# A change to a kernel

A Trainium2 kernel in raw Bass. Each change is traced through the code before it is run; then its result is given, and at the end why.

## The inputs

From the reference program:

~~~python
D_MODEL = 1024
BATCH = 1
SEQ = 512
DEPTH = 2
GRID_W = 64
CTX_LEN = 256
N_Q_HEADS = 8
N_KV_HEADS = 2
GROUP = N_Q_HEADS // N_KV_HEADS
HEAD_DIM = 64
ATTN_WIDTH = N_Q_HEADS * HEAD_DIM
KV_WIDTH = N_KV_HEADS * HEAD_DIM
CONV_WIDTH = D_MODEL - ATTN_WIDTH
IN_WIDTH = ATTN_WIDTH + 2 * KV_WIDTH + 2 * CONV_WIDTH
CONV_KERNEL = 31
CONV_PAD = CONV_KERNEL // 2
WINDOW = 128
BLOCK_Q = 128
SPAN = BLOCK_Q + 2 * WINDOW
D_FF = -(-8 * D_MODEL // (3 * 256)) * 256
ROPE_BASE = 10000.0
ROPE_HALF = HEAD_DIM // 2
ROPE_FREQS = HEAD_DIM // 4
EPS = 1e-6
NEG_INF = -1e30
SCALE = HEAD_DIM ** -0.5
kernel_name = "hybrid_swa_conformer_dit"
_drawn_inputs = setup_inputs
def setup_inputs(seed: int = 0) -> dict:
    key = jax.random.key(seed)
    ks = jax.random.split(key, 20)
    f32 = jnp.float32
    nrm = lambda k, shape, s: jax.random.normal(k, shape, f32) * s
    return {
        "x": nrm(ks[0], (BATCH, SEQ, D_MODEL), 1.0),
        "c": nrm(ks[1], (BATCH, D_MODEL), 1.0),
        "ctx": nrm(ks[2], (BATCH, CTX_LEN, D_MODEL), 1.0),
        "c_ctx": nrm(ks[3], (D_MODEL,), 1.0),
        "w_ada": nrm(ks[4], (DEPTH, D_MODEL, 6 * D_MODEL), D_MODEL ** -0.5),
        "b_ada": nrm(ks[5], (DEPTH, 6 * D_MODEL), 0.02),
        "g_mix": 1.0 + nrm(ks[6], (DEPTH, D_MODEL), 0.05),
        "w_in": nrm(ks[7], (DEPTH, D_MODEL, IN_WIDTH), D_MODEL ** -0.5),
        "attn_sink": nrm(ks[8], (DEPTH, N_Q_HEADS), 1.0),
        "w_dw": nrm(ks[9], (DEPTH, CONV_KERNEL, CONV_WIDTH), CONV_KERNEL ** -0.5),
        "b_dw": nrm(ks[10], (DEPTH, CONV_WIDTH), 0.02),
        "ln_g": 1.0 + nrm(ks[11], (DEPTH, CONV_WIDTH), 0.05),
        "ln_b": nrm(ks[12], (DEPTH, CONV_WIDTH), 0.02),
        "g_attn_out": 1.0 + nrm(ks[13], (DEPTH, ATTN_WIDTH), 0.05),
        "g_conv_out": 1.0 + nrm(ks[14], (DEPTH, CONV_WIDTH), 0.05),
        "w_out": nrm(ks[15], (DEPTH, D_MODEL, D_MODEL), D_MODEL ** -0.5),
        "g_ffn": 1.0 + nrm(ks[16], (DEPTH, D_MODEL), 0.05),
        "w_gate_up": nrm(ks[17], (DEPTH, D_MODEL, 2 * D_FF), D_MODEL ** -0.5),
        "w_down": nrm(ks[18], (DEPTH, D_FF, D_MODEL), D_FF ** -0.5),
        "g_final": 1.0 + nrm(ks[19], (D_MODEL,), 0.05),
    }
def setup_inputs(seed=0):
    import zlib
    import numpy as np
    out = dict(_drawn_inputs(seed))
    spreads = {}
    factors = {'attn_sink': 8.0, 'b_dw': 3.931, 'ln_b': 5.275}
    for name, (base, spread) in spreads.items():
        noise = np.random.default_rng([zlib.crc32(name.encode()), seed]).standard_normal(out[name].shape)
        drawn = base * np.exp(spread * noise) if base else spread * noise
        out[name] = __import__('jax').numpy.asarray(drawn.astype(out[name].dtype))
    for name, factor in factors.items():
        out[name] = (out[name] * factor).astype(out[name].dtype)
    return out
~~~

## The kernel

This version passes the check below. Parts that the changes do not touch are left out, as marked.

~~~python
import math
from contextlib import ExitStack
import numpy as np
import concourse.bass as bass
from concourse import mybir
F32, F32R, BF16 = mybir.dt.float32, mybir.dt.float32r, mybir.dt.bfloat16
ALU, ACT, AX = mybir.AluOpType, mybir.ActivationFunctionType, mybir.AxisListType
P = 128
D = 1024
DT = D // P
DEPTH = 2
N, L = 512, 256
T = N + L
TB, NB, LB = T // P, N // P, L // P
HEADS, KV, HD = 8, 2, 64
GRP = HEADS // KV
AW = HEADS * HD
CW = D - AW
CT = CW // P
TAPS = 31
PAD = TAPS // 2
# ... lines 22 to 33 left out
CC = N + PAD
# ... lines 35 to 81 left out
def hybrid_backbone(nc, xT, params, w_ada, w_conv, w_mix, w_out, w_gu, w_dn0, w_dn1, w_dn2,
                    rope, ident_in, masks_in, out):
    with ExitStack() as ctx:
        def sb(name, shape, dt=F32):
            return ctx.enter_context(nc.sbuf_tensor(name, shape, dt))
        def sem(name):
            return ctx.enter_context(nc.semaphore(name))
        x = sb("x", [P, DT, T])
        raw = [sb(f"raw{j}", [P, DT, P]) for j in range(2)]
        wH = [sb(f"w_high{j}", [P, DT, P], F32R) for j in range(2)]
        wL = [sb(f"w_low{j}", [P, DT, P], F32R) for j in range(2)]
# ... lines 93 to 100 left out
        ssum = sb("ssum", [P, T])
        sq = [sb(f"sq{j}", [P, T]) for j in range(2)]
        tmp = [sb(f"tmp{j}", [P, T]) for j in range(2)]
        act_out = sb("act_out", [P, T])
        rs = sb("inv_root", [P, T])
# ... lines 106 to 117 left out
        ident = sb("ident", [P, P])
        identb = sb("identb", [P, P], BF16)
        maskb = sb("maskb", [P, 2, P], BF16)
        mean_col = sb("mean_col", [P, 2])
        ones = sb("ones", [P, P])
        pick = sb("pick_stream", [P, 2, 32])
        per_tok = sb("per_tok", [P, 2, TB])
        mx = sb("row_max", [P, 4])
        marks = sb("marks", [P, 2])
        nmax = sb("neg_max", [P, 4])
        nsink = sb("nsink", [P, DEPTH, HEADS])
# ... lines 129 to 135 stand in the diff
            with ExitStack() as s:
                z = s.enter_context(nc.sbuf_tensor("z_padded", [P, CT, ZW], F32))
                cv = s.enter_context(nc.sbuf_tensor("conv", [P, CT, T], F32))
                K2 = s.enter_context(nc.sbuf_tensor("k_stacked", [P, KV, 2, T], F32R))
                Q2 = s.enter_context(nc.sbuf_tensor("q_stacked", [P, HEADS, T], F32R))
            with ExitStack() as s:
                conv_high = s.enter_context(nc.sbuf_tensor("conv_high", [P, CT, ZW], F32R))
                conv_low = s.enter_context(nc.sbuf_tensor("conv_low", [P, CT, T], F32R))
                s.enter_context(nc.sbuf_tensor("gap_k_stacked", [P, KV * 2 * T], F32))
                attn_high = s.enter_context(nc.sbuf_tensor("attn_high", [P, CT, T], F32R))
                attn_low = s.enter_context(nc.sbuf_tensor("attn_low", [P, CT, T], F32R))
            with ExitStack() as s:
                s.enter_context(nc.sbuf_tensor("gap_z_conv", [P, CT * (ZW + T)], F32))
                s.enter_context(nc.sbuf_tensor("gap_k", [P, KV * 2 * T + HEADS * T - 2 * SH * RW], F32))
# ... lines 150 to 152 left out
            with ExitStack() as s:
                s.enter_context(nc.sbuf_tensor("gap_conv", [P, CT * (ZW + T)], F32))
                ada_in_u = s.enter_context(nc.sbuf_tensor("ada_in_u", [P, AGW], F32))
            with ExitStack() as s:
                s.enter_context(nc.sbuf_tensor("gap_ff", [P, 2 * max(CHUNKS) * T + 16], F32))
                ada_in_ff = s.enter_context(nc.sbuf_tensor("ada_in_ff", [P, AGW], F32))
            with ExitStack() as s:
                s.enter_context(nc.sbuf_tensor("gap_line", [P, 8], F32))
# ... lines 161 to 168 left out
        with ExitStack() as s:
            prob = s.enter_context(nc.sbuf_tensor("prob", [P, 3, 5 * P], F32))
            V = s.enter_context(nc.sbuf_tensor("v_tokens", [P, TB, KV * HD], F32))
            s.enter_context(nc.sbuf_tensor("gap", [P, CT * HW - 5 * P * 3 - TB * KV * HD], F32))
            aT = s.enter_context(nc.sbuf_tensor("attn_out", [P, CT, T], F32))
            s.enter_context(nc.sbuf_tensor("gap2", [P, CT * (HW - T)], F32))
            PT = s.enter_context(nc.sbuf_tensor("probT", [P, 2, 5, GRP, P], F32))
        bank = ctx.enter_context(nc.psum_tensor("banks", [P, 8, 512], F32))
        wide = bank[:].rearrange("p b n -> p (b n)")
        ADA, SMALL, BC, PTB = 4, 5, 6, 4
        probs = [prob[:, 0, :], prob[:, 1, :], prob[:, 2, :], act_out[:, 0:5 * P]]
        def score_place(u, keys):
            at = 1024 * (u % 2) + (P if len(keys) == 5 else 0)
# ... lines 182 to 190 left out
        w_high, w_low = sem("w_high_ready"), sem("w_low_ready")
        gemm = sem("gemm_tile_done")
        slot_free = [sem(f"slot_read_out{j}") for j in range(2)]
        consts, cond_ok, casts_ok, nsink_ok = sem("constants_set"), sem("cond_ready"), sem("casts_ready"), sem("neg_sink_ready")
# ... lines 195 to 197 left out
        sum_ok, tok_mm, tok_root = sem("feature_sum_ready"), sem("token_mean_done"), sem("token_root_done")
        diag_ok, bc_ok = sem("diagonal_ready"), sem("stat_broadcast_done")
        sq_ok, sq_used = sem("square_ready"), sem("square_added")
        high_ok, h_ok, rs_ok = sem("h_high_ready"), sem("h_tile_ready"), sem("inv_root_ready")
# ... lines 202 to 213 left out
        ln_d, ln_y, ln_s = sem("conv_centred"), sem("conv_scaled"), sem("conv_silu_done")
        conv_sum, conv_hi, conv_lo = sem("conv_sum_ready"), sem("conv_high_ready"), sem("conv_low_ready")
# ... lines 216 to 220 left out
        def col(name, i, layer=0):
# ... lines 222 to 231 left out
        def product(slot, context):
            if context:
                return wide[:, 1024 * slot:1024 * slot + T], lambda ap: ap[:, 0:T]
            return bank[:, 2 * slot:2 * slot + 2, 0:N // 2], lambda ap: ap[:, 0:N].rearrange("p (h n) -> p h n", h=2)
        def gains(layer, which, context, k):
            return [(a, b, gain[:, layer, which, k, v:v + 1]) for a, b, v in streams(context)]
        def normal_from(layer, c):
            return DT if layer == 0 else PLAIN if c == 0 else 0
# ... lines 240 to 250 stand in the diff
                h_index[s] = n
                n += CT if s[1] == "an" else DT
        sq_index, n = {}, 0
        for l in range(DEPTH):
            for s, tiles in [("x", DT)] * (l == 0) + [("cn", CT), ("an", CT), ("oa", DT), ("dn2", DT)]:
                sq_index[l, s] = n
                n += tiles
        groups = [(l, q) for l in range(DEPTH) for q in range(len(queries(l)))]
        group_index = {g: i for i, g in enumerate(groups)}
        ADA_IN = {(0, "u"): 1, (0, "qkv"): 2, (0, "gu0"): 3, (0, "gu1"): 4, (0, "dn1"): 5}
        ON_PE = ("u", "qkv")
# ... lines 262 to 266 left out
        def ada_units(layer, name, block):
# ... lines 268 to 270 left out
            at = (0, 1, 1, 2, 2, 3, 3, 4) if name == "qkv" else [blocks // DT * k for k in range(DT)]
# ... lines 272 to 288 left out
        def _(sp):
# ... lines 290 to 297 left out
            def load_first(j):
                sp.dma_start(raw[j][:].rearrange("p k m -> p (k m)"), w_mix[0, j, 0]).then_inc(raw_in[j], 16)
# ... lines 300 to 310 left out
            for layer in range(DEPTH):
                for name, pairs, ktiles in PHASES:
# ... lines 313 to 319 left out
                    if (layer, name) in ADA_IN:
                        late = []
                        for i in range(pairs):
                            for j in range(2):
                                if base + i > 0:
                                    sp.wait_ge(w_low, 2 * (base + i) + j - 1)
# ... lines 326 to 331 left out
                    else:
                        with sp.Fori(0, pairs) as i:
                            for j in range(2):
                                sp.wait_ge(w_low, i * 2 + (2 * base + j - 1))
# ... lines 336 to 341 left out
        def _(pe):
            mm = nc.tensor.matmul
# ... lines 344 to 351 left out
            def ada_sum(g):
                pe.wait_ge(ada_read, DT * (g - 2))
                for v in range(2):
                    for q in range(4):
                        last = mm(bank[32 * q:32 * q + 32, ADA, :], pick[:, v, :], ada_sums[v][:, 512 * q:512 * q + 512],
                                  start=(v == 0), stop=(v == 1), tile_position=(0, 32 * q))
                last.then_inc(ada_mm, 1)
            def ada_turn(g):
                pe.wait_ge(ada_rowed, g + 1)
                for j in range(4):
# ... lines 362 to 368 stand in the diff
            def stat_tokens(key, blocks):
                sum_ready(key)
                width = mean_col[:, 0:1] if key[1] in ("n1", "n2") else mean_col[:, 1:2]
                for b in range(blocks):
                    last = mm(bank[:, SMALL, b:b + 1], ssum[:, P * b:P * b + P], width, start=True, stop=True)
                last.then_inc(tok_mm, 1)
            def stat_broadcast(key, blocks):
                if key[1] == "mean":
                    sum_ready(key)
                    pe.wait_ge(conv_ok, (CT - 1) * (key[0] + 1))
                    lat, con = ssum[:, 0:N], ssum[:, N:T]
                else:
                    pe.wait_ge(diag_ok, root_index[key] + 1)
                    if key[1] == "cn":
                        pe.wait_ge(a_ok, group_index[key[0], len(queries(key[0])) - 1] + 1)
                    if key[1] == "an":
                        pe.wait_ge(rs_ok, rs_index[key[0], "cn"] + 1)
# ... lines 386 to 390 left out
                last.then_inc(bc_ok, 1)
# ... lines 392 to 405 left out
            def gemm_block(layer, name, i, j, ktiles, rhsH, rhsL, cols, ready=None, after=()):
                pe.wait_ge(w_low, i * 2 + (2 * FIRST[layer, name] + j + 1))
# ... lines 408 to 410 left out
            def conv_tile(layer, k):
# ... lines 412 to 415 left out
                if k == 1:
                    pe.wait_ge(rs_ok, rs_index[layer, "n1"] + 1)
# ... lines 418 to 426 left out
            def last_gu(c):
                layer, name = 1, f"gu{c}"
                key = (layer, "n2")
                plain = normal_from(layer, c)
# ... lines 431 to 471 left out
            def out_phase(layer, name, blocks):
                high, low = (conv_high, conv_low) if name == "ob" else (attn_high, attn_low)
                for t in range(DT):
                    i, j, m = t // 4, t // 2 % 2, t % 2
                    if m == 0:
                        pe.wait_ge(w_low, 2 * (FIRST[layer, name] + i) + j + 1)
# ... lines 478 to 493 left out
            def attention(layer, blocks):
# ... lines 495 to 497 left out
                def scores(n):
# ... lines 499 to 512 left out
                    parts, at = [], first
# ... lines 514 to 526 left out
                def turn(n):
# ... lines 528 to 533 left out
                    for m in range(len(keys)):
                        last = nc.tensor.transpose(wide[:, 512 * PTB + P * m:512 * PTB + P * m + P],
                                                   probs[u % 4][:, P * m:P * m + P], ident[:])
                    last.then_inc(pt_ps, 1)
                def values(q, m):
                    g, b, keys = qs[q]
                    n = group_index[layer, q]
# ... lines 541 to 547 stand in the diff
                        last = mm(bank[HD * odd:HD * odd + HD, BC + n % 2, 0:2 * P], V[:, keys[m], HD * g:HD * g + HD],
                                  PT[:, n % 2, m, 2 * odd:2 * odd + 2, :].rearrange("p h q -> p (h q)"),
                                  start=(m == 0), stop=(m == len(keys) - 1), tile_position=(0, HD * odd))
# ... lines 551 to 553 left out
                gemm_block(layer, "qkv", 2, 1, DT, hH, hL, mod_cols(blocks == TB),
                           after=[(4, lambda: scores(0))])
                if turn_last:
                    ada_turn(ADA_IN[layer, "qkv"])
# ... lines 558 to 566 left out
                for n in range(len(order)):
# ... lines 568 to 570 left out
                    if n >= GRP:
                        q = n // GRP - 1
                        for m in range(len(qs[q][2])):
                            if m * GRP // len(qs[q][2]) == n % GRP:
# ... lines 575 to 585 stand in the diff
                    stat_tokens((0, "n1"), TB)
                elif k == 4:
                    stat_broadcast((0, "n1"), TB)
                else:
                    keep_busy(3)
            pe.wait_ge(const_in, 16)
            ada_turn(0)
            keep_busy(9)
            for layer in range(DEPTH):
# ... lines 595 to 617 left out
                            conv_tile(layer, CONV_AFTER["qkv", 2 * i + j])
                attention(layer, blocks)
                stat_tokens((layer, "cn"), blocks)
# ... lines 621 to 623 left out
                for c, tiles in enumerate(CHUNKS):
                    if layer:
                        last_gu(c)
                    else:
                        phase(layer, f"gu{c}", DT, hH, hL, mod_cols(context), (h_ok, h_index[layer, "n2"]) if c == 0 else None,
# ... lines 629 to 646 stand in the diff
            def square(series, layer, k, src):
                n = sq_index[layer, series] + k
                if n >= 2:
                    act.wait_ge(sq_used, n - 1)
                w = src.shape[-1]
                f(sq[n % 2][:, 0:w], src, ACT.Square).then_inc(sq_ok, 1)
            def root(key, blocks):
                act.wait_ge(tok_mm, root_index[key] + 1)
# ... lines 655 to 662 stand in the diff
                last.then_inc(high_ok, 1)
            def shift_high(layer, shift):
                for at in (N, HW - 2):
                    last = f(hH[:, :, at:at + 2], mod[:, layer, shift * DT:(shift + 1) * DT, :], ACT.Copy)
                last.then_inc(sh_high, 1)
            def ada_rows(g):
# ... lines 669 to 671 left out
                f(ada_row[g], bank[:, ADA, :], ACT.Copy).then_inc(ada_rowed, 1)
# ... lines 673 to 675 left out
            def conv_copy(layer, k, width):
                act.wait_ge(conv_mm, (CT - 1) * layer + k)
                f(cv[:, k, 0:width], wide[:, 512 * BC:512 * BC + width], ACT.Identity, bias=col("b_dw", k, layer))\
                    .then_inc(conv_ok, 1)
            def q_high(layer, t, width):
                head, j = 2 * (ROPE_INDEX[t] - 1), t % 2
                act.wait_ge(r_ok, 5 * layer + ROPE_INDEX[t] + 1)
# ... lines 683 to 698 stand in the diff
                order = [(q, i) for q in range(len(qs)) for i in range(GRP)]
                unit0 = GRP * group_index[layer, 0]
                def exponential(n):
# ... lines 702 to 710 left out
                def prob_turned(n):
# ... lines 712 to 717 left out
                    f(PT[:, group % 2, 0:w, i % 2 * 2 + i // 2, :],
                      wide[:, 512 * PTB:512 * PTB + P * w].rearrange("p (k q) -> p k q", k=w), ACT.Copy).then_inc(pt_ok, 1)
# ... lines 720 to 731 left out
            act.wait_ge(consts, 5)
            f(cond[:, :, 0:2], par[:, OFF["cond"]:OFF["cond"] + 2 * DT].rearrange("p (k v) -> p k v", v=2),
              ACT.Silu).then_inc(cond_ok, 1)
# ... lines 735 to 740 left out
            f(maskb[:].rearrange("p m t -> p (m t)"), act_out[:, 0:2 * P], ACT.Copy).then_inc(casts_ok, 1)
# ... lines 742 to 751 left out
            for layer in range(DEPTH):
# ... lines 753 to 772 left out
                def swish(k):
                    act.wait_ge(ln_y, CT * layer + k + 1)
                    f(cv[:, k, 0:width], z[:, k, 0:width], ACT.Silu, bias=col("ln_b", k, layer),
                      scale=col("ln_g", k, layer)).then_inc(ln_s, 1)
                early = CT - 1 if context else CT
                for t in range(V_TILE):
                    split_high(layer, "qkv", t // 2, t % 2)
                    if t == 1:
                        for k in range(CT):
                            act.wait_ge(ln_d, CT * layer + k + 1)
                            f(cv[:, k, 0:width], z[:, k, 0:width], ACT.Square).then_inc(dev_ok, 1)
# ... lines 784 to 790 stand in the diff
                        q_high(layer, t, width)
                    else:
                        act.wait_ge(r_ok, 5 * layer + 1)
                        for g in range(KV):
                            for half in range(2):
                                last = f(K2[HD * half:HD * half + HD, g, 0, :], tmp[0][HD * g:HD * g + HD, :], ACT.Copy)
# ... lines 797 to 805 left out
                act.wait_ge(slot_free[0], USES[layer, "qkv"] + 3)
# ... lines 807 to 816 left out
                for t in range(DT):
# ... lines 818 to 821 left out
                    if t == 5:
                        for k in range(CT):
                            act.wait_ge(an_ok, CT * layer + k + 1)
                            f(attn_high[:, k, 0:width], aT[:, k, 0:width], ACT.Copy).then_inc(high_ok, 1)
# ... lines 826 to 836 left out
                for c, tiles in enumerate(CHUNKS):
                    gu, dn = f"gu{c}", f"dn{c}"
                    ff = layer * FT + sum(CHUNKS[:c])
                    def gu_pair(i, first=False):
                        split_high(layer, gu, i, 0)
                        act.wait_ge(slot_free[0], i + (USES[layer, gu] + 1))
                        for a, b, v in streams(context):
                            last = f(act_out[:, a:b], tmp[0][:, a:b], ACT.Silu, bias=shifted[:, 0, v:v + 1])
                        last.then_inc(gate_ok, 1)
                        if first and (layer, gu) in SUM_IN:
                            ada_rows(SUM_IN[layer, gu])
                        split_high(layer, gu, i, 1)
                        act.wait_ge(ff_ok, i + (ff + 1))
                        f(ffH[layer][:, i, 0:width], tmp[1][:, 0:width], ACT.Copy).then_inc(ff_high, 1)
                    def normal_high(first, last):
                        for k in range(first, last):
                            act.wait_ge(hn_scaled, k + 1)
                            f(hn_high[:, k, :], hn[:, k % HN_RING, :], ACT.Identity,
                              bias=mod[:, layer, 3 * DT + k, 0:1]).then_inc(hn_hi, 1)
                    def gu_normal(i):
                        split_high(layer, gu, i, 0)
                        f(act_out[:, 0:N], bank[:, 0, 0:N], ACT.Silu).then_inc(slot_free[0], 1)
                        split_high(layer, gu, i, 1)
                        act.wait_ge(slot_free[1], i + (USES[layer, gu] + 1))
                        f(ffH[layer][:, i, 0:N], tmp[1][:, 0:N], ACT.Copy).then_inc(ff_high, 1)
                    if layer == 0:
                        gu_pair(0, first=True)
                        with act.Fori(1, tiles - 1) as i:
                            gu_pair(i)
                        gu_pair(tiles - 1)
                    else:
# ... lines 868 to 874 stand in the diff
                    def dn_pair(i, more=True, first=False):
                        for j in range(2):
                            if more:
                                split_high(layer, dn, i, j)
                            if first and j == 0 and (layer, dn) in SUM_IN:
                                ada_rows(SUM_IN[layer, dn])
                            if c == 2:
                                n, t = sq_index[layer, "dn2"], i * 2 + j
                                act.wait_ge(slot_free[j], i + (USES[layer, dn] + 1))
                                if layer + 1 < DEPTH:
                                    for a, b, v in streams(True):
                                        last = f(hH[:, t, hcols(a, b)], x[:, t, a:b], ACT.Copy,
                                                 scale=gain[:, layer + 1, 0, bass.ds(t, 1), v])
# ... lines 888 to 893 stand in the diff
                        shift_high(layer + 1, 0)
                    if c < 2:
                        dn_pair(0, first=True)
# ... lines 897 to 901 left out
                    dn_pair(PAIRS_OF[dn] - 1, more=(layer, c) != (DEPTH - 1, 2))
            root((DEPTH, "n1"), NB)
        @block.vector
        def _(dve):
            chain = Chain(dve, dve_self)
# ... lines 907 to 916 stand in the diff
                if k:
                    dve.wait_ge(sq_used, n)
                    tt(ssum[:, 0:width], ssum[:, 0:width], sq[n % 2][:, 0:width], ALU.add).then_inc(sq_used, 1)
                else:
                    nc.vector.tensor_copy(ssum[:, 0:width], sq[n % 2][:, 0:width]).then_inc(sq_used, 1)
            def sum_done(series, layer, tiles):
                dve.wait_ge(sq_used, sq_index[layer, series] + tiles)
                nc.vector.tensor_copy(marks[:, 0:1], ssum[:, 0:1]).then_inc(sum_ok, 1)
            def diagonal(key, blocks):
                n = root_index[key] + 1
# ... lines 927 to 944 left out
            def scale_product(slot, context):
                src, like = product(slot, context)
                nc.vector.tensor_copy(shifted[:, slot, :], shift_cols(slot))
                tt(like(tmp[slot]), src, like(rs), ALU.mult).then_inc(slot_free[slot], 1)
# ... lines 949 to 1000 left out
            def attention(layer, width, context):
# ... lines 1002 to 1015 left out
                def add_sink(n):
                    u, c = unit0 + n, (unit0 + n) % 4
                    dve.wait_ge(exp_ok, u + 1)
                    tt(psums[:, c:c + 1], psums[:, c:c + 1], esink[:, c:c + 1], ALU.add).then_inc(sink_ok, 1)
# ... lines 1020 to 1028 left out
                def group_out(q):
                    (g, b, _), n = qs[q], group_index[layer, q]
                    dve.wait_ge(pv_ok, n + 1)
                    nc.vector.tensor_copy(aT[:, 2 * g:2 * g + 2, P * b:P * b + P],
                                          bank[:, BC + n % 2, 0:2 * P].rearrange("p (h q) -> p h q", h=2)).then_inc(a_ok, 1)
# ... lines 1034 to 1036 left out
                ada_after(layer, "qkv")
                for n in range(-3, len(order)):
# ... lines 1039 to 1042 left out
                    if 0 <= n + 2 < len(order):
                        invert(n + 2)
                    if n + 4 < len(order):
# ... lines 1046 to 1059 stand in the diff
                    if n % GRP == 0 and n >= 2 * GRP:
                        group_out(n // GRP - 2)
                group_out(len(qs) - 2)
                group_out(len(qs) - 1)
            def rope_product(layer, t, context):
                dve.wait_ge(gemm, 2 * USES[layer, "qkv"] + t + 1)
                if t == 2:
                    dve.wait_ge(k_low, layer + 1)
                elif t > 2:
                    dve.wait_ge(q_ok, CT * layer + t - 2)
                scale_product(t % 2, context)
            def rope_turn(layer, t, context, parts=(0, 1, 2, 3)):
# ... lines 1072 to 1074 left out
                if 0 in parts:
                    if layer + t:
                        dve.wait_ge(r_ok, 5 * layer + ROPE_INDEX[t])
                    dve.wait_ge(slot_free[j], USES[layer, "qkv"] + t // 2 + 1)
# ... lines 1079 to 1088 left out
                if 3 in parts:
                    tt(r[:, 0:N], r[:, 0:N], rot[:, 0:N], ALU.add).then_inc(r_ok, 1)
            def q_low(layer, t, width, parts=(0, 1)):
# ... lines 1092 to 1095 left out
                if 1 in parts:
                    tt(Q2[0:HD, head + 1, 0:width], tmp[j][HD:P, 0:width], f32(Q2[HD:P, head + 1, 0:width]),
                       ALU.subtract).then_inc(q_ok, 1)
            dve.wait_ge(par_in, 16)
            for layer in range(DEPTH):
                o = layer * LAYER_COLS + OFF["sink"]
                ts(nsink[:, layer, :], par[:, o:o + HEADS], -1.0, None, ALU.mult).then_inc(nsink_ok, 1)
# ... lines 1103 to 1105 left out
            def first_low(j):
                dve.wait_ge(w_high, j + 1)
                tt(wL[j][:], raw[j][:], f32(wH[j][:]), ALU.subtract).then_inc(w_low, 1)
            dve.wait_ge(const_in, 16)
            dve.wait_ge(nsink_ok, DEPTH)
# ... lines 1111 to 1118 left out
            for layer in range(DEPTH):
# ... lines 1120 to 1124 left out
                dve.wait_ge(rs_ok, rs_index[layer, "n1"] + 1)
                def taps(first, last):
                    if first == 0:
                        dve.wait_ge(zpad, layer + 1)
                    for j in range(first, last):
                        for a, b, v in streams(context):
                            at = (CC if v else 0) + j
# ... lines 1132 to 1140 left out
                def u_pair(i):
# ... lines 1142 to 1153 left out
                    for a, b, v in streams(context):
                        at = PAD if a == 0 else CC + PAD
# ... lines 1156 to 1163 left out
                for t in range(V_TILE):
                    if t == 1:
                        dve.wait_ge(bc_ok, stat_index[layer, "mean"] + 1)
                        for k in range(CT):
                            for a, b, _v in streams(context):
                                last = stt(out=z[:, k, a:b], in0=wide[:, 512 * BC + a:512 * BC + b], scalar=-1.0 / CW,
# ... lines 1170 to 1175 stand in the diff
                    if t == 2:
                        diagonal((layer, "var"), blocks)
                    rope_turn(layer, t, context or t == 0)
                    if t == 0:
                        dve.wait_ge(qk_high, 5 * layer + 1)
                        for g in range(KV):
                            own = slice(HD * g, HD * g + HD)
                            last = tt(K2[own, g, 1, :], tmp[0][own, :], f32(K2[own, g, 0, :]), ALU.subtract)
# ... lines 1184 to 1190 left out
                dve.wait_ge(tok_mm, root_index[layer, "cn"] + 1)
# ... lines 1192 to 1194 left out
                dve.wait_ge(rs_ok, rs_index[layer, "cn"] + 1)
                for t in range(DT):
# ... lines 1197 to 1201 left out
                    if t == 4:
                        dve.wait_ge(bc_ok, stat_index[layer, "an"] + 1)
                        for k in range(CT):
                            stt(out=aT[:, k, 0:width], in0=aT[:, k, 0:width], scalar=col("g_attn", k, layer),
                                in1=wide[:, 512 * BC:512 * BC + width], op0=ALU.mult, op1=ALU.mult).then_inc(an_ok, 1)
                    if t == 6:
                        for k in range(CT):
                            dve.wait_ge(high_ok, h_index[layer, "an"] + k + 1)
                            tt(attn_low[:, k, 0:width], aT[:, k, 0:width], f32(attn_high[:, k, 0:width]),
                               ALU.subtract).then_inc(h_ok, 1)
# ... lines 1212 to 1227 left out
                dve.wait_ge(rs_ok, rs_index[layer, "n2"] + 1)
                for c, tiles in enumerate(CHUNKS):
                    gu, dn = f"gu{c}", f"dn{c}"
                    ff = layer * FT + sum(CHUNKS[:c])
                    def gu_pair(i, between=None):
                        dve.wait_ge(gemm, i * 2 + (2 * USES[layer, gu] + 1))
                        scale_product(0, context)
                        split_low(layer, gu, i, 0)
                        if between is not None:
                            between()
                        if isinstance(i, int):
                            for u in ada_units(layer, gu, 2 * i):
                                ada_multiply(u)
                        dve.wait_ge(gemm, i * 2 + (2 * USES[layer, gu] + 2))
                        scale_product(1, context)
                        split_low(layer, gu, i, 1)
                        dve.wait_ge(slot_free[1], i + (USES[layer, gu] + 1))
                        dve.wait_ge(gate_ok, i + (gates_before(layer, "gu") + sum(CHUNKS[:c]) + 1))
                        for a, b, v in streams(context):
                            last = stt(out=tmp[1][:, a:b], in0=tmp[1][:, a:b], scalar=shifted[:, 1, v:v + 1],
                                       in1=act_out[:, a:b], op0=ALU.add, op1=ALU.mult)
                        last.then_inc(ff_ok, 1)
                        dve.wait_ge(ff_high, i + (ff + 1))
                        tt(ffL[layer][:, i, 0:width], tmp[1][:, 0:width], f32(ffH[layer][:, i, 0:width]), ALU.subtract)\
                            .then_inc(ff_low, 1)
                        dve.wait_ge(ff_low, i + (ff + 1))
                    def normal_product(first, last):
                        for k in range(first, last):
                            if k >= HN_RING:
                                dve.wait_ge(hn_ok, k - HN_RING + 1)
                            stt(out=hn[:, k % HN_RING, :], in0=x[:, k, 0:N], scalar=gain[:, layer, 1, k, 0:1],
                                in1=rs[:, 0:N], op0=ALU.mult, op1=ALU.mult).then_inc(hn_scaled, 1)
                    def normal_low(first, last):
                        for k in range(first, last):
                            dve.wait_ge(hn_hi, k + 1)
                            stt(out=hn_low[:, k, :], in0=hn[:, k % HN_RING, :], scalar=mod[:, layer, 3 * DT + k, 0:1],
                                in1=f32(hn_high[:, k, :]), op0=ALU.add, op1=ALU.subtract).then_inc(hn_ok, 1)
                    def gu_normal(i):
                        split_low(layer, gu, i, 0)
                        dve.wait_ge(gemm, i * 2 + (2 * USES[layer, gu] + 2))
                        dve.wait_ge(slot_free[0], i + (USES[layer, gu] + 1))
                        tt(tmp[1][:, 0:N], bank[:, 2, 0:N], act_out[:, 0:N], ALU.mult).then_inc(slot_free[1], 1)
                        split_low(layer, gu, i, 1)
                        dve.wait_ge(ff_high, i + (ff + 1))
                        tt(ffL[layer][:, i, 0:N], tmp[1][:, 0:N], f32(ffH[layer][:, i, 0:N]), ALU.subtract).then_inc(ff_low, 1)
                        dve.wait_ge(ff_low, i + (ff + 1))
# ... lines 1274 to 1283 stand in the diff
                    apart = 0 if layer else tiles - 1 if (layer, gu) in ADA_IN else 1
                    for i in range(apart):
                        gu_pair(i)
                        if i == 0 and (layer, gu) in SUM_IN:
                            ada_columns(SUM_IN[layer, gu])
                    if layer == 0 and apart < tiles - 1:
                        with dve.Fori(apart, tiles - 1) as i:
                            gu_pair(i)
                    if layer == 0:
                        gu_pair(tiles - 1)
                    def dn_pair(i, more=True):
                        for j in range(2):
# ... lines 1296 to 1303 left out
                            if c == 2:
                                if layer + 1 < DEPTH:
                                    dve.wait_ge(high_ok, t + (h_index[layer + 1, "n1"] + 1))
                                    for a, b, v in streams(True):
                                        last = stt(out=hL[:, t, hcols(a, b)], in0=x[:, t, a:b],
# ... lines 1309 to 1314 stand in the diff
                                tt(ssum[:, 0:width], ssum[:, 0:width], sq[j][:, 0:width], ALU.add).then_inc(sq_used, 1)
                    if c == 2:
                        if layer + 1 < DEPTH:
                            shift_low(layer + 1, 0)
                        chain.link(nc.vector.memset(ssum[:, 0:width], 0.0))
# ... lines 1320 to 1322 left out
                        if i == 0 and (layer, dn) in SUM_IN:
                            ada_columns(SUM_IN[layer, dn])
                    if apart < PAIRS_OF[dn] - 1:
# ... lines 1326 to 1332 stand in the diff
            for k in range(DT):
                stt(out=x[:, k, 0:N], in0=x[:, k, 0:N], scalar=col("g_final", k), in1=wide[:, 512 * BC:512 * BC + N],
                    op0=ALU.mult, op1=ALU.mult).then_inc(y_ok, 1)
        @block.gpsimd
        def _(pool):
            chain = Chain(pool, pool_self)
            nc.gpsimd.memset(cond[:], 0.0).then_inc(consts, 1)
            nc.gpsimd.memset(eps[:], EPS).then_inc(consts, 1)
            nc.gpsimd.memset(ones[:], 1.0).then_inc(consts, 1)
            nc.gpsimd.memset(pick[:], 0.0).then_inc(consts, 1)
            pool.wait_ge(consts, 4)
# ... lines 1344 to 1346 left out
            nc.gpsimd.memset(mean_col[:, 1:2], 1.0 / CW).then_inc(consts, 1)
# ... lines 1348 to 1365 left out
            for layer in range(DEPTH):
# ... lines 1367 to 1383 left out
                pool.wait_ge(conv_ok, (CT - 1) * layer + 1)
                chain.link(nc.gpsimd.tensor_tensor(ssum[:, 0:w], cv[:, 0, 0:w], cv[:, 1, 0:w], ALU.add))
                pool.wait_ge(conv_ok, (CT - 1) * layer + 2)
# ... lines 1387 to 1404 stand in the diff
                pool.wait_ge(dev_ok, CT * layer + 3)
# ... lines 1406 to 1416 stand in the diff
def ktiles_after(layer, name, i):
    p = FIRST[layer, name] + (i if isinstance(i, int) else 0) + 1
# ... lines 1419 to 1424 left out
def conv_blocks(w):
    taps = np.zeros((DEPTH, TG * SH, CW), np.float32)
# ... lines 1427 to 1444 left out
    return rope, np.eye(P, dtype=np.float32), masks
def kernel(**inputs):
# ... lines 1447 to 1459 left out
    q_k_v, half = AW + 2 * KV * HD, AW + 2 * KV * HD + CW
# ... lines 1461 to 1486 left out
~~~

## The check

Each version is built for the chip and then run in the instruction-level simulator with its race detector on. The run must end, and the outputs must be finite and agree with the reference within bounds. A version can fail by a data race, a semaphore race, a deadlock, NaN or inf, wrong values, a read of memory that it has not written, or a refusal by the build. The simulator fills memory that was never written with NaN and refuses most reads of bytes that still belong to an earlier tile.

## Change 1, to the kernel above

~~~diff
--- before.py
+++ after.py
@@ -129,7 +129,7 @@
         esink = sb("esink", [P, 4])
         psums = sb("psums", [P, 4])
         eps = sb("eps", [P, 1])
-        sum_mark = sb("sum_mark", [P, 1])
+        sb("gap_mark", [P, 1])
         with ExitStack() as h_scope:
             hH = h_scope.enter_context(nc.sbuf_tensor("h_high", [P, DT, HW], F32R))
             hL = h_scope.enter_context(nc.sbuf_tensor("h_low", [P, DT, HW], F32R))
@@ -240,11 +240,11 @@
         def shift_cols(slot):
             return bank[:, 2 * slot + 1, L:L + 2]
         STATS = [(l, s) for l in range(DEPTH) for s in ("n1", "mean", "var", "cn", "an", "n2")] + [(DEPTH, "n1")]
-        sum_index = {s: i for i, s in enumerate([s for s in STATS if s[1] in ("n1", "an", "n2")])}
-        conv_sum_index = {s: i for i, s in enumerate([s for s in STATS if s[1] in ("mean", "var", "cn")])}
+        sum_index = {s: i for i, s in enumerate([s for s in STATS if s[1] in ("n1", "cn", "an", "n2")])}
+        conv_sum_index = {s: i for i, s in enumerate([s for s in STATS if s[1] in ("mean", "var")])}
         stat_index = {s: i for i, s in enumerate(STATS)}
         root_index = {s: i for i, s in enumerate([s for s in STATS if s[1] != "mean"])}
-        rs_index = {s: i for i, s in enumerate([s for s in STATS if s[1] not in ("mean", "an")])}
+        rs_index = {s: i for i, s in enumerate([s for s in STATS if s[1] not in ("mean", "var", "an")])}
         h_index, n = {}, 0
         for s in STATS[:-1]:
             if s[1] in ("n1", "an", "n2"):
@@ -362,7 +362,7 @@
                     last = nc.tensor.transpose(bank[:, SMALL, P * j:P * j + P], ada_row[g][:, P * j:P * j + P], ident[:])
                 last.then_inc(ada_tr, 1)
             def sum_ready(key):
-                if key[1] in ("mean", "var", "cn"):
+                if key[1] in ("mean", "var"):
                     pe.wait_ge(conv_sum, conv_sum_index[key] + 1)
                 else:
                     pe.wait_ge(sum_ok, sum_index[key] + 1)
@@ -541,7 +541,7 @@
                     if m == 0:
                         pe.wait_ge(pt_ok, GRP * (n + 1))
                         if q == 0:
-                            pe.wait_ge(rs_ok, rs_index[layer, "var"] + 1)
+                            pe.wait_ge(ln_y, CT * (layer + 1))
                         if n >= 2:
                             pe.wait_ge(a_ok, n - 1)
                     for odd in range(2):
@@ -575,11 +575,11 @@
                                 values(q, m)
                 for m in range(len(qs[-1][2])):
                     values(len(qs) - 1, m)
-            pe.wait_ge(consts, 5)
-            pe.wait_ge(cond_ok, 1)
             def keep_busy(n):
                 for _ in range(n):
                     mm(bank[:, 3, 0:2 * P], ones[:], cond[:].rearrange("p k v -> p (k v)"), start=True, stop=True)
+            pe.wait_ge(consts, 5)
+            pe.wait_ge(cond_ok, 1)
             for k in range(DT):
                 ada_unit((0, k))
                 if k == 2:
@@ -629,18 +629,33 @@
                               (layer, "n2") if c == 0 else None, blocks)
                     phase(layer, f"dn{c}", tiles, ffH[layer], ffL[layer], tok_cols(context, False),
                           (ff_low, layer * FT + sum(CHUNKS[:c])))
-            stat_tokens((DEPTH, "n1"), NB)
+            last_sq = sq_index[DEPTH - 1, "dn2"] + DT
+            keep_busy(4)
+            pe.wait_ge(sq_used, last_sq - 1)
+            for b in range(NB):
+                mm(bank[:, SMALL, b:b + 1], ssum[:, P * b:P * b + P], mean_col[:, 0:1], start=b == 0, stop=False,
+                   skip_group_check=True)
+            keep_busy(2)
+            pe.wait_ge(sq_ok, last_sq)
+            for b in range(NB):
+                last = mm(bank[:, SMALL, b:b + 1], sq[(DT - 1) % 2][:, P * b:P * b + P], mean_col[:, 0:1], start=False,
+                          stop=b == NB - 1, skip_group_check=True)
+            last.then_inc(tok_mm, 1)
+            keep_busy(4)
             stat_broadcast((DEPTH, "n1"), NB)
         @block.scalar
         def _(act):
             f = nc.scalar.activation
-            def split_high(layer, name, i, j):
+            def split_high(layer, name, i, j, half=None):
                 step = 4 if name in ("oa", "ob") else 2
                 done = 2 * USES[layer, name] + (2 * j + 2 if step == 4 else j + 1)
                 act.wait_ge(gemm, i * step + done)
                 act.wait_ge(raw_in[j], i * 16 + 16 * (FIRST[layer, name] + 2))
                 k = ktiles_after(layer, name, i)
-                f(wH[j][:, 0:k, :], raw[j][:, 0:k, :], ACT.Copy).then_inc(w_high, 1)
+                at = slice(0, k) if half is None else slice(k // 2 * half, k // 2 * (half + 1))
+                last = f(wH[j][:, at, :], raw[j][:, at, :], ACT.Copy)
+                if half in (None, 1):
+                    last.then_inc(w_high, 1)
             def first_high(j):
                 act.wait_ge(raw_in[j], 16)
                 f(wH[j][:], raw[j][:], ACT.Copy).then_inc(w_high, 1)
@@ -655,8 +670,7 @@
                 f(per_tok[:, 0, 0:blocks], bank[:, SMALL, 0:blocks], ACT.Sqrt, bias=eps[:]).then_inc(tok_root, 1)
             def copy_root(key, width):
                 act.wait_ge(bc_ok, stat_index[key] + 1)
-                to = sq[1] if key[1] == "var" else rs
-                f(to[:, 0:width], wide[:, 512 * BC:512 * BC + width], ACT.Copy).then_inc(rs_ok, 1)
+                f(rs[:, 0:width], wide[:, 512 * BC:512 * BC + width], ACT.Copy).then_inc(rs_ok, 1)
             def high(k, src, scales):
                 for a, b, scale in scales:
                     last = f(hH[:, k, hcols(a, b)], src[:, a:b], ACT.Copy, scale=scale)
@@ -683,16 +697,17 @@
                 f(Q2[0:HD, head, 0:width], tmp[j][0:HD, 0:width], ACT.Copy)
                 f(Q2[HD:P, head + 1, 0:width], tmp[j][HD:P, 0:width], ACT.Copy).then_inc(qk_high, 1)
             def conv_norm(layer, n, width):
-                if n in (20, 21):
-                    split_high(layer, "qkv", 2, n - 20)
+                if n in (17, 18, 19, 20):
+                    split_high(layer, "qkv", 2, (n - 17) // 2, (n - 17) % 2)
                 elif n == 8:
                     q_high(layer, LAST_Q, width)
-                elif n in (9, 10, 11, 12):
-                    k = n - 9
+                elif n in (23, 24, 25, 26):
+                    k = n - 23
                     act.wait_ge(ln_s, CT * layer + k + 1)
                     square("cn", layer, k, cv[:, k, 0:width])
-                elif n in (13, 14, 15, 16):
-                    k = n - 13
+                elif n in (10, 11, 12, 13):
+                    k = n - 10
+                    act.wait_ge(ln_s, CT * layer + k + 1)
                     f(conv_high[:, k, 0:width], cv[:, k, 0:width], ACT.Copy, scale=col("g_conv", k, layer)).then_inc(conv_hi, 1)
             def attention(layer, width):
                 qs = queries(layer)
@@ -784,7 +799,6 @@
                     if t == 2:
                         root((layer, "var"), blocks)
                     if t == 3:
-                        copy_root((layer, "var"), width)
                         for k in range(early):
                             swish(k)
                     if t:
@@ -868,7 +882,7 @@
                         plain = normal_from(layer, c)
                         for i in range(plain):
                             gu_pair(i)
-                            normal_high(*((0, 3), (3, 6), (6, 8))[i])
+                            normal_high(*((0, 3), (3, DT), (DT, DT))[i])
                         with act.Fori(plain, tiles - 1) as i:
                             gu_normal(i)
                         gu_normal(tiles - 1)
@@ -888,6 +902,8 @@
                                     last.then_inc(high_ok, 1)
                                 act.wait_ge(sq_used, i * 2 + (n + j - 1))
                                 f(sq[j][:, 0:width], x[:, t, 0:width], ACT.Square).then_inc(sq_ok, 1)
+                    if c == 2 and layer + 1 == DEPTH:
+                        f(esink[:, 0:1], eps[:], ACT.Sqrt)
                     if c == 2 and layer + 1 < DEPTH:
                         act.wait_ge(ada_cols, AG * (layer + 1) + 1)
                         act.wait_ge(gemm, 2 * USES[layer, "dn2"])
@@ -907,10 +923,13 @@
             tt, stt, ts = nc.vector.tensor_tensor, nc.vector.scalar_tensor_tensor, nc.vector.tensor_scalar
             def f32(ap):
                 return ap.bitcast(F32)
-            def split_low(layer, name, i, j):
+            def split_low(layer, name, i, j, half=None):
                 dve.wait_ge(w_high, i * 2 + (2 * FIRST[layer, name] + j + 3))
                 k = ktiles_after(layer, name, i)
-                tt(wL[j][:, 0:k, :], raw[j][:, 0:k, :], f32(wH[j][:, 0:k, :]), ALU.subtract).then_inc(w_low, 1)
+                at = slice(0, k) if half is None else slice(k // 2 * half, k // 2 * (half + 1))
+                last = tt(wL[j][:, at, :], raw[j][:, at, :], f32(wH[j][:, at, :]), ALU.subtract)
+                if half in (None, 1):
+                    last.then_inc(w_low, 1)
             def add_square(series, layer, k, width):
                 n = sq_index[layer, series] + k
                 dve.wait_ge(sq_ok, n + 1)
@@ -1046,14 +1065,23 @@
                         neg_max(n + 4)
                     if 0 <= n + 2 < len(order):
                         divide(n + 2)
-                    if n in (22, 23):
-                        split_low(layer, "qkv", 2, n - 22)
+                    if n in (22, 23, 24, 25):
+                        split_low(layer, "qkv", 2, (n - 22) // 2, n % 2)
+                    if n == 27:
+                        m = sq_index[layer, "cn"]
+                        dve.wait_ge(tok_mm, root_index[layer, "var"] + 1)
+                        dve.wait_ge(sq_ok, m + 2)
+                        tt(ssum[:, 0:width], sq[m % 2][:, 0:width], sq[(m + 1) % 2][:, 0:width], ALU.add).then_inc(sq_used, 2)
+                    if n in (28, 29):
+                        add_square("cn", layer, n - 26, width)
+                    if n == 30:
+                        sum_done("cn", layer, CT)
                     if n in (1, 3, 5, 7):
                         rope_turn(layer, LAST_Q, context, (n // 2,))
                     if n in (9, 10):
                         q_low(layer, LAST_Q, width, (n - 9,))
-                    if n in (17, 18, 19, 20):
-                        k = n - 17
+                    if n in (14, 15, 16, 17):
+                        k = n - 14
                         dve.wait_ge(conv_hi, CT * layer + k + 1)
                         stt(out=conv_low[:, k, 0:width], in0=cv[:, k, 0:width], scalar=col("g_conv", k, layer),
                             in1=f32(conv_high[:, k, 0:width]), op0=ALU.mult, op1=ALU.subtract).then_inc(conv_lo, 1)
@@ -1170,6 +1198,11 @@
                                            in1=cv[:, k, a:b], op0=ALU.mult, op1=ALU.add)
                             last.then_inc(ln_d, 1)
                     rope_product(layer, t, context or t == 0)
+                    if t == 3:
+                        dve.wait_ge(bc_ok, stat_index[layer, "var"] + 1)
+                        for k in range(CT):
+                            tt(z[:, k, 0:width], z[:, k, 0:width], wide[:, 512 * BC:512 * BC + width], ALU.mult)\
+                                .then_inc(ln_y, 1)
                     split_low(layer, "qkv", t // 2, t % 2)
                     if t > 1:
                         q_low(layer, t - 1, width)
@@ -1274,10 +1307,8 @@
                     if layer:
                         plain = normal_from(layer, c)
                         for i in range(plain):
-                            gu_pair(i, (lambda: normal_low(0, 3), lambda: normal_low(3, 6))[i - 1] if i else None)
-                            normal_product(*((0, 3), (3, 6), (6, 8))[i])
-                        if plain:
-                            normal_low(6, 8)
+                            gu_pair(i, (lambda: normal_low(0, 3), lambda: normal_low(3, DT))[i - 1] if i else None)
+                            normal_product(*((0, 3), (3, DT), (DT, DT))[i])
                         with dve.Fori(plain, tiles - 1) as i:
                             gu_normal(i)
                         gu_normal(tiles - 1)
@@ -1309,6 +1340,8 @@
                                                    scalar=gain[:, layer + 1, 0, bass.ds(t, 1), v],
                                                    in1=f32(hH[:, t, hcols(a, b)]), op0=ALU.mult, op1=ALU.subtract)
                                     last.then_inc(h_ok, 1)
+                                if not more and j == 1:
+                                    break
                                 n = sq_index[layer, "dn2"]
                                 dve.wait_ge(sq_ok, i * 2 + (n + j + 1))
                                 dve.wait_ge(sq_used, i * 2 + (n + j))
@@ -1326,7 +1359,7 @@
                         with dve.Fori(apart, PAIRS_OF[dn] - 1) as i:
                             dn_pair(i)
                     dn_pair(PAIRS_OF[dn] - 1, more=(layer, c) != (DEPTH - 1, 2))
-                    if c == 2:
+                    if c == 2 and layer + 1 < DEPTH:
                         sum_done("dn2", layer, DT)
             diagonal((DEPTH, "n1"), NB)
             dve.wait_ge(bc_ok, stat_index[DEPTH, "n1"] + 1)
@@ -1387,18 +1420,6 @@
                 chain.link(nc.gpsimd.tensor_tensor(ssum[:, 0:w], ssum[:, 0:w], cv[:, 2, 0:w], ALU.add))
                 pool.wait_ge(conv_ok, (CT - 1) * layer + 3)
                 nc.gpsimd.tensor_tensor(ssum[:, 0:w], ssum[:, 0:w], cv[:, 3, 0:w], ALU.add).then_inc(conv_sum, 1)
-                def sum_squares(series):
-                    n = sq_index[layer, series]
-                    pool.wait_ge(sq_ok, n + 2)
-                    nc.gpsimd.tensor_tensor(ssum[:, 0:w], sq[n % 2][:, 0:w], sq[(n + 1) % 2][:, 0:w], ALU.add)\
-                        .then_inc(sq_used, 2)
-                    for k in (2, 3):
-                        pool.wait_ge(sq_ok, n + k + 1)
-                        pool.wait_ge(sq_used, n + k)
-                        nc.gpsimd.tensor_tensor(ssum[:, 0:w], ssum[:, 0:w], sq[(n + k) % 2][:, 0:w], ALU.add)\
-                            .then_inc(sq_used, 1)
-                    pool.wait_ge(sq_used, n + 4)
-                    nc.gpsimd.tensor_copy(sum_mark[:], ssum[:, 0:1]).then_inc(conv_sum, 1)
                 pool.wait_ge(bc_ok, stat_index[layer, "mean"] + 1)
                 pool.wait_ge(dev_ok, CT * layer + 2)
                 chain.link(nc.gpsimd.tensor_tensor(ssum[:, 0:w], cv[:, 0, 0:w], cv[:, 1, 0:w], ALU.add))
@@ -1406,11 +1427,6 @@
                 chain.link(nc.gpsimd.tensor_tensor(ssum[:, 0:w], ssum[:, 0:w], cv[:, 2, 0:w], ALU.add))
                 pool.wait_ge(dev_ok, CT * layer + 4)
                 nc.gpsimd.tensor_tensor(ssum[:, 0:w], ssum[:, 0:w], cv[:, 3, 0:w], ALU.add).then_inc(conv_sum, 1)
-                pool.wait_ge(rs_ok, rs_index[layer, "var"] + 1)
-                for k in range(CT):
-                    nc.gpsimd.tensor_tensor(z[:, k, 0:w], z[:, k, 0:w], sq[1][:, 0:w], ALU.mult).then_inc(ln_y, 1)
-                pool.wait_ge(tok_mm, root_index[layer, "var"] + 1)
-                sum_squares("cn")
                 for t in range(DT):
                     pool.wait_ge(slot_free[t % 2], USES[layer, "ob"] + t // 2 + 1)
                     nc.gpsimd.tensor_tensor(x[:, t, 0:w], x[:, t, 0:w], tmp[t % 2][:, 0:w], ALU.add).then_inc(x_added, 1)
~~~

### Trace

1. The diff in order.
 - `sum_mark` becomes a gap of the same size.
 - The stat index tables move "cn" to `sum_ok` and drop "var" from `rs_ok`; `sum_ready` follows.
 - `values` waits on `ln_y` instead of `rs_ok`.
 - `keep_busy` is defined earlier. The PE tail splits the last mean over `ssum` and `sq[1]` in bank SMALL, with fillers in bank 3.
 - `split_high`/`split_low` gain halves; `copy_root` always writes `rs`.
 - `conv_norm` is renumbered: qkv splits 17–20, `conv_high` 10–13, "cn" squares 23–26. ACT's var copy goes; `normal_high` chunks change; ACT writes `esink` with Sqrt.
 - DVE: split halves at 22–25, "cn" sum at 27–30, `conv_low` at 14–17, the `z` product at t == 3, `normal_low` chunks, a `break` for the last square, `sum_done("dn2")` only for layer 0.
 - Pool loses the `z` product and `sum_squares`.

2. Counts. `sum_index` runs n1, cn, an, n2: layer 0 gives 0..3, layer 1 gives 4..7, final n1 8. The final key no longer uses `sum_ready`, and DVE now calls `sum_done` for "cn". `rs_index` gives n1, cn, n2 = 0, 1, 2, and `copy_root` for var is gone. `conv_sum` gets mean and var, two per layer, and `conv_sum_index` counts two. These agree.

3. The `z` product. Is the DVE read of `z` ordered after the DVE write at t == 1? ACT squares wait on `ln_d`, Pool's sum on `dev_ok`, PE on `conv_sum`, root on `tok_mm`, and DVE waits `bc_ok` for var. That chain closes both the read-after-write and the overwrite under ACT's Square. `values` waits `ln_y >= CT*(layer+1)`, 4 in layer 0, before writing BC. The place of the var broadcast on PE is in left-out lines.

4. Halves. For k = 8, slices are 0:4 and 4:8; only half 1 increments. DVE at 22, 23 gives j = 0 with n % 2 = 0, 1; 24, 25 give j = 1. Every slice is covered once, and ACT 17..20 gives the same pairs.

5. PE tail. The last DVE add is tile 6, so `sq_used` reaches last_sq - 1, which PE awaits; the square of tile 7 is in `sq[1]` and PE awaits `sq_ok`. In SMALL only b = 0 has start; the Trainium skill's PSUM page says that clears the bank's bits, so b = 1..3 overwrite and the second pass adds. The fillers write bank 3; whether tile 7 of dn2 is still being read there depends on `tok_cols` and left-out DVE lines. The `esink` write comes long after its last reader. `normal_low(3, DT)` covers tiles 3..7 before the third pair; ring reuse waits on `hn_ok`, which `HN_RING` (left out) decides.

6. Memory under the squares. The scopes give `z` then `cv`, and again `conv_high` [P, CT, ZW] then `conv_low` [P, CT, T]. All are 4-byte, so `conv_low[:, k]` is exactly `cv[:, k]`. Before the change the squares (9–12) preceded `conv_high` (13–16) on ACT, so `conv_hi` also said that the squares had read `cv`. Now `conv_hi` is given at 10–13, DVE overwrites `cv` with the low parts at 14–17, and ACT squares `cv` at 23–26. By then DVE has passed 17, since ACT needs later negative maxima. The squares would be of rounding remainders, and the inverse root far too large. That is a finite wrong result, if the run gets that far.

7. The "cn" handshake in layer 0. m = `sq_index[0,"cn"]` = 8, and `sq_used` stands at 8 after the eight x squares. `square` waits `sq_used >= n - 1`:
 - k = 0 (ACT 23): 7, met.
 - k = 1 (ACT 24): 8, met.
 - k = 2 (ACT 25): 9, not met.
 The only remaining source is DVE at n == 27, `.then_inc(sq_used, 2)`. Pool used to supply it from its own queue, outside both attention loops. Can DVE reach 27 while ACT stands at 25?

8. What DVE needs first. In iteration 27 it runs `invert(29)`, `neg_max(31)` and `divide(29)` before the new block. `divide(29)` needs exponential 29. `neg_max(31)` needs scores 31, and `score_place` has two slots (`u % 2`), so that slot must be released by exponential 29. The left-out part should handle `add_sink(n + 2)` ahead of `invert(n + 2)`, waiting on `exp_ok` for unit 29.

9. How far ahead is ACT? The calls are left out, so the lead is bounded from printed lines. At step 8 ACT runs `q_high`, needing `r_ok` from DVE 7, hence exponential 9; the passing code therefore leads by one at least. Passing 25 needs exponential 29 already issued, a lead of four. There are four `probs` buffers and a single PTB area that ACT itself empties with `prob_turned`, so a lead of five would need the turn of unit n + 1, which must wait for ACT to empty PTB of unit n. A lead of two or three is the natural shape, and then ACT 25 waits for DVE 27 while DVE waits for an exponential queued behind ACT 25. The skill calls ACT and DVE queues strict FIFO, so neither steps around.

10. The other engines. PE cannot break the ring: the missing units are exponentials on ACT. Pool no longer increments `sq_used`.

11. Weighing. Two faults stand: the squares read overwritten `cv` (visible only when the run ends), and the two-deep `sq` ring ties ACT 25 to DVE 27 in layer 0's attention. The second would stop the run before any output is compared. Its certainty rests on ACT's lead in left-out lines; if the lead is large enough, wrong values follow. The forecast is a stall.

Verdict before the run: it deadlocks (chance of passing: 4 in 100).

### Result

The version read memory that it had not written, or went out of bounds.

~~~text
RuntimeError: Attempt to read data for sbuf tensor conv (id: 51) accessed memory that's potentially conflicting with
  - conv_low (line 143, 
~~~

## Trying a fix

Step 6 found this fault: the refused read of `conv` is the square of `cv`, and `conv_low` has taken those bytes at DVE 14 to 17. The low parts must follow the squares; step 7's ring wait also needs an earlier pair sum, and step 5's fillers need `slot_free`.

~~~diff
--- before.py
+++ after.py
@@ -631,4 +631,5 @@
                           (ff_low, layer * FT + sum(CHUNKS[:c])))
             last_sq = sq_index[DEPTH - 1, "dn2"] + DT
+            pe.wait_ge(slot_free[1], USES[DEPTH - 1, "dn2"] + PAIRS_OF["dn2"])
             keep_busy(4)
             pe.wait_ge(sq_used, last_sq - 1)
@@ -702,6 +703,6 @@
                 elif n == 8:
                     q_high(layer, LAST_Q, width)
-                elif n in (23, 24, 25, 26):
-                    k = n - 23
+                elif n in (21, 22, 25, 26):
+                    k = (21, 22, 25, 26).index(n)
                     act.wait_ge(ln_s, CT * layer + k + 1)
                     square("cn", layer, k, cv[:, k, 0:width])
@@ -1068,5 +1069,5 @@
                     if n in (22, 23, 24, 25):
                         split_low(layer, "qkv", 2, (n - 22) // 2, n % 2)
-                    if n == 27:
+                    if n == 24:
                         m = sq_index[layer, "cn"]
                         dve.wait_ge(tok_mm, root_index[layer, "var"] + 1)
@@ -1081,6 +1082,6 @@
                     if n in (9, 10):
                         q_low(layer, LAST_Q, width, (n - 9,))
-                    if n in (14, 15, 16, 17):
-                        k = n - 14
+                    if n in (27, 28, 29, 30):
+                        k = n - 27
                         dve.wait_ge(conv_hi, CT * layer + k + 1)
                         stt(out=conv_low[:, k, 0:width], in0=cv[:, k, 0:width], scalar=col("g_conv", k, layer),
~~~

Each low part at DVE 27 to 30 follows an `sq_ok` wait that counts its square. The pair sum at 24 follows ACT 22 by two and precedes ACT 25 by one, gaps that the passing kernel already had in `split_low` and `q_high`, so the ring should turn. The tail wait keeps fillers out of bank 3 until tile 7 of dn2 has been read out. Left-out consumers of `conv_lo` and the other tail orders remain the risk; a pass is likelier than not. Chance of passing: 72 in 100.

The patched version passed the check.

The pass bears out that the squares of `cv` must precede the low parts. It does not test the earlier pair sum or the `slot_free` wait alone: both rest on guesses at left-out lines, so "step 5's fillers need `slot_free`" is unproven. The fault is cured. Given up are the early low parts and fillers beside the last product's read-out. Squares before `conv_high` would also keep `conv_hi` as the cover, provided that the pair sum still comes early enough for the third square. The patched version was not run on a chip.

## Why change 1 failed

The deciding rule is the checker's, in the message: bytes of an overlapping later tensor may not be read as the old one. In the passing kernel ACT squared at 9 to 12 and made the high parts at 13 to 16, so `conv_hi` on an in-order queue covered the squares too. A chip would be harmed too (not run): the code gives it squares of low parts.

The trace in hindsight. Step 6 found the cause but called it "a finite wrong result, if the run gets that far". The check refuses the read itself, so the run ends before any output is compared.

Step 11 then ranked the stall first: "The second would stop the run before any output is compared". It never compared the two positions. Step 7 had already counted k = 0 at ACT 23 as "7, met" and k = 1 at 24 as "8, met"; the stall could begin only at ACT 25. The bad read therefore comes two turns earlier even if the stall is real.

Step 9's "natural shape" of the lead is an estimate, not a derivation, so the ring is likely but no run showed it. The patched version avoids the question: its third square, at ACT 25, needs the DVE increment at n = 24 instead of 27, and the fourth, at 26, needs 10, which the same increment of 2 supplies.

Step 5 misplaced one call without effect on the result: `normal_low(3, DT)` is handed to `gu_pair(2, ...)` as `between`, so it runs inside the third pair, after its first `split_low`, and not before the pair.

To carry over. When reads of a buffer move later past a semaphore that released its bytes to an overlapping tensor, and no other wait holds the overwrite back, treat the first such read as a failure under this check. Place it by queue position against any suspected stall before ranking the two.
